# A change to a kernel

A Trainium2 kernel in raw Bass. Each change is traced through the code before it is run; then its result is given, and at the end why.

## The inputs

From the reference program:

~~~python
D_MODEL = 1024
BATCH = 1
SEQ = 512
DEPTH = 2
RMS_EPS = 1e-6
L2_EPS = 1e-6
CHUNK = 64
CONV_K = 4
GDN_HEADS = 4
GDN_DK = 128
GDN_DV = 128
HGRN_HEADS = 4
HGRN_DK = 128
HGRN_DV = 128
RET_HEADS = 4
RET_DK = D_MODEL // RET_HEADS
RET_DV = 2 * RET_DK
ROPE_BASE = 10000.0
N_GROUPS = 4
EXPERTS_PER_GROUP = 4
N_EXPERTS = N_GROUPS * EXPERTS_PER_GROUP
D_EXPERT = 256
TOP_K_INNER = 2
N_EVEN = (DEPTH + 1) // 2
N_ODD = DEPTH // 2
GDN_QK_W = GDN_HEADS * GDN_DK
GDN_V_W = GDN_HEADS * GDN_DV
GDN_CONV_W = 2 * GDN_QK_W + GDN_V_W
HGRN_K_W = HGRN_HEADS * HGRN_DK
HGRN_V_W = HGRN_HEADS * HGRN_DV
EVEN_SPLITS = (GDN_CONV_W, GDN_V_W, GDN_HEADS, GDN_HEADS, HGRN_K_W, HGRN_K_W, HGRN_V_W, HGRN_V_W)
EVEN_IN = sum(EVEN_SPLITS)
EVEN_MIX_W = GDN_V_W + HGRN_V_W
RET_QK_W = RET_HEADS * RET_DK
RET_V_W = RET_HEADS * RET_DV
ODD_SPLITS = (RET_QK_W, RET_QK_W, RET_V_W, RET_V_W)
ODD_IN = sum(ODD_SPLITS)
ODD_MIX_W = RET_V_W
kernel_name = 'hybrid_gdn_hgrn2_retnet_hmoe'
def setup_inputs(seed: int = 0) -> dict:
    key = jax.random.key(seed)
    ks = jax.random.split(key, 24)
    f32 = jnp.float32
    def normal(k, shape, scale):
        return scale * jax.random.normal(k, shape, f32)
    def gain(k, shape):
        return 1.0 + 0.02 * jax.random.normal(k, shape, f32)
    dt = jnp.exp(jax.random.uniform(ks[6], (N_EVEN, GDN_HEADS), f32, math.log(1e-3), math.log(1e-1)))
    return {
        'x': normal(ks[0], (BATCH, SEQ, D_MODEL), 1.0),
        'norm_mix_w': gain(ks[1], (DEPTH, D_MODEL)),
        'norm_ffn_w': gain(ks[2], (DEPTH, D_MODEL)),
        'even_w_in': normal(ks[3], (N_EVEN, D_MODEL, EVEN_IN), D_MODEL ** -0.5),
        'gdn_conv_w': normal(ks[4], (N_EVEN, CONV_K, GDN_CONV_W), CONV_K ** -0.5),
        'gdn_a_log': jnp.log(jax.random.uniform(ks[5], (N_EVEN, GDN_HEADS), f32, 1.0, 16.0)),
        'gdn_dt_bias': dt + jnp.log(-jnp.expm1(-dt)),
        'gdn_norm_w': gain(ks[7], (N_EVEN, GDN_DV)),
        'hgrn_lb_logits': normal(ks[8], (DEPTH + 1, HGRN_K_W), 0.1),
        'hgrn_norm_w': gain(ks[9], (N_EVEN, HGRN_DV)),
        'even_w_out': normal(ks[10], (N_EVEN, EVEN_MIX_W, D_MODEL), EVEN_MIX_W ** -0.5),
        'odd_w_in': normal(ks[11], (N_ODD, D_MODEL, ODD_IN), D_MODEL ** -0.5),
        'ret_norm_w': gain(ks[12], (N_ODD, RET_DV)),
        'odd_w_out': normal(ks[13], (N_ODD, ODD_MIX_W, D_MODEL), ODD_MIX_W ** -0.5),
        'router_c_w': normal(ks[14], (DEPTH, D_MODEL, N_GROUPS), D_MODEL ** -0.5),
        'router_c_b': normal(ks[15], (DEPTH, N_GROUPS), 0.01),
        'router_f_w': normal(ks[16], (DEPTH, D_MODEL, N_EXPERTS), D_MODEL ** -0.5),
        'router_f_b': normal(ks[17], (DEPTH, N_EXPERTS), 0.01),
        'moe_w_gate_up': normal(ks[18], (DEPTH, N_EXPERTS, D_MODEL, 2 * D_EXPERT), D_MODEL ** -0.5),
        'moe_w_down': normal(ks[19], (DEPTH, N_EXPERTS, D_EXPERT, D_MODEL), D_EXPERT ** -0.5),
        'final_norm_w': gain(ks[20], (D_MODEL,)),
    }
def setup_inputs(seed=0):
    import zlib
    import numpy as np
    out = dict(_drawn_inputs(seed))
    spreads = {}
    factors = {'hgrn_lb_logits': 8.0,
     'ret_norm_w': 4.38,
     'router_c_b': 4.778,
     'router_f_b': 4.415,
     'final_norm_w': 2.957}
    for name, (base, spread) in spreads.items():
        noise = np.random.default_rng([zlib.crc32(name.encode()), seed]).standard_normal(out[name].shape)
        drawn = base * np.exp(spread * noise) if base else spread * noise
        out[name] = jnp.asarray(drawn.astype(out[name].dtype))
    for name, factor in factors.items():
        out[name] = (out[name] * factor).astype(out[name].dtype)
    return out
~~~

## The kernel

This version passes the check below. Parts that the changes do not touch are left out, as marked.

~~~python
from contextlib import ExitStack
import concourse.bass as bass
from concourse import mybir
import numpy as np
F32 = mybir.dt.float32
F32R = mybir.dt.float32r
I32 = mybir.dt.int32
I8 = mybir.dt.int8
BF16 = mybir.dt.bfloat16
U32 = mybir.dt.uint32
ALU = mybir.AluOpType
ACT = mybir.ActivationFunctionType
AX = mybir.AxisListType
P = 128
SEQ = 512
DM = 1024
NT = SEQ // P
KD = DM // P
NH = 4
# ... lines 20 to 24 left out
NE = 16
NG = 4
EPG = 4
# ... lines 28 to 33 left out
SLOT_TILES = NE + 7
EMPTY = 4096.0
LEVELS = (1, 2, 4, 8, 16, 32)
DVE_LO = range(26, 36)
# ... lines 38 to 47 left out
MOE_PIECE = (4 * 10, 4 * 26 + 6 * NE)
# ... lines 49 to 65 left out
def dve_splits_at(step):
    k = step[0]
    if k == "part" and step[1] == 7:
        at = splits_at(step) if step[3][0] > 0 else {0: [first_piece(7) + 2], 1: [first_piece(7) + 3]}.get(step[2], [])
    elif k == "piece" or k == "part" and step[3][0] == 0:
        at = [first_piece(step[1]) + step[2] + 2]
    else:
        at = []
    return [i for i in at if i in DVE_LO]
def raw_slot(i):
    for m in MOE_PIECE:
# ... lines 77 to 88 left out
def rot_index(db):
    return [b for b, (_, w, _) in enumerate(BLOCKS) if isinstance(w, tuple) and w[0] in ("rq", "rk")].index(db)
def rotary(i):
    if any(m <= i < m + 6 * NE for m in MOE_PIECE):
        return False
    which = BLOCKS[i // 4 if i < MOE_PIECE[0] else (i - 6 * NE) // 4][1]
# ... lines 95 to 97 left out
    return "dve" if kind.endswith("out") or isinstance(which, tuple) and which[0] != "rg" else "act"
def evac_count(db, t):
    return 4 * sum(evac_engine(b) == evac_engine(db) for b in range(db)) + t + 1
# ... lines 101 to 107 stand in the diff
    return {0: (0,), 1: (1, 2), 3: (3, 4), 5: (5, 6)}.get(c, ())
def schedule():
    s = [("norm", 0)]
# ... lines 111 to 115 left out
    def part(db, kp, *ts):
        return ("part", db, kp, ts)
# ... lines 118 to 129 left out
    s += [part(4, 0, 2, 3), ("X", 0), ("X", 1), part(4, 1, 0, 1), ("M", 0), ("M", 1)]
# ... lines 131 to 236 left out
def build(nc, a, out):
    ctx = ExitStack()
    with ctx:
# ... lines 240 to 248 left out
        X = sb("x", [P, NT, DM])
        HTH = sb("hT_hi", [P, KD, SEQ], F32R)
        HTL = sb("hT_lo", [P, KD, SEQ], F32R)
# ... lines 252 to 256 left out
        small = sb("small", [P, 420])
        wba_h = sb("wba_hi", [P, KD, 8], F32R)
        wba_l = sb("wba_lo", [P, KD, 8], F32R)
        S = sb("state", [P, 512])
# ... lines 261 to 266 left out
        idx = sb("slot_rows", [P, 2, SLOT_TILES], I32)
        cur = sb("cur_rows", [P, 4], U32)
        eid = sb("overflow_expert", [1, 8], I32)
        ps = ctx.enter_context(nc.psum_tensor("ps", [P, 8, 512], F32))
        def reg(off, n):
            return ar[:, off:off + n]
        def rounded(off, n):
            return ar_r[:, off:off + n]
        def v3(ap, k):
            return ap.rearrange("p (k n) -> p k n", k=k)
        ss = small[:, 0:4]
        ms = small[:, 4:8]
        rs = small[:, 8:12]
        mhalf, phalf = small[:, 12:28], small[:, 28:44]
        onec = small[:, 412:413]
# ... lines 282 to 359 left out
        def hrow(T):
            return reg(4096 + 1024 * T if T < 2 else 9216 + 1024 * (T - 2), 1024)
        def wb(n):
            return ps[:, 0:2, :].rearrange("p b n -> p (b n)") if n == 0 else reg(6144, 1024)
# ... lines 364 to 376 left out
        def s_(name):
            if name not in SEM:
                SEM[name] = sem(name)
            return SEM[name]
# ... lines 381 to 460 left out
        class Line:
# ... lines 462 to 471 left out
            def read(self, ins, name):
                assert SIDE[SIDE_AT[name]][1] == self.who, name
                assert SIDE_READ[name] == self.reads + 1, (name, SIDE_READ[name], self.reads)
                self.reads += 1
# ... lines 476 to 481 stand in the diff
            pair = ap.rearrange("p x (b u) -> p x b u", u=2 * s)
            return pair[:, :, :, 0:s], pair[:, :, :, s:2 * s]
        def level_made(n, pr):
            return 2 * n + pr + 1
        def cols(T, w=P):
            return slice(T * w, T * w + w)
        def mm3(dst, lh, ll, rh, rl, first, last):
            nc.tensor.matmul(dst, lh, rh, start=first, stop=False)
# ... lines 490 to 499 left out
        RO = 12288
        def bf(off, n):
# ... lines 502 to 516 stand in the diff
        above = v3(reg(RO + 1064, 48), NE)
        ovc, ovx, onesrow = (reg(RO + 1112 + 18 * n, NE + 1) for n in range(3))
        ovt = reg(RO + 1166, NE)
        slotf = reg(RO + 1182, 8)
        slots_u, slotA, slotB = (reg(RO + n, 8).bitcast(U32) for n in (1190, 1198, 2554))
        rw = v3(reg(RO + 1206, 160), 8)
        iotas = reg(RO + 1366, 43 + SLOT_TILES + P)
# ... lines 524 to 537 stand in the diff
        nw = reg(RO + 2554 + 8, KD)
        w12 = small[:, 404:412]
        def overflow_flag(eng, l):
# ... lines 541 to 558 left out
        def _(sp):
            def load_x(T):
                sp.dma_start(X[:, T, :], a["x"][0].rearrange("(T p) d -> T p d", p=P)[T]).then_inc(s_(f"x_loaded{T}"), 16)
# ... lines 562 to 604 left out
            after = MOE_PIECE[0] + 6 * NE
# ... lines 606 to 621 left out
        def _(pool):
            L = Line(pool, "pool")
            def lo(i):
                if i >= NPIECE or lo_by_dve(i):
                    return
                pool.wait_ge(hi_done, i + 1)
                wait_spl_free(pool, i)
                pool.tensor_tensor(columns_of(i, wl[:, i % NSPL, :, :]), raw_columns(i), columns_of(i, wh[:, i % NSPL, :, :]).bitcast(F32),
                                   ALU.subtract).then_inc(lo_pool, 1)
            def first_lo(n):
                if n == 0:
                    for i in range(3):
                        lo(i)
            def rsqrt(dst, src, n, ready, count, on):
                pool.wait_ge(ready, count)
                pool.tensor_tensor(dst, src, mhalf[:, 0:n], ALU.pow).then_inc(on, 1)
            def norm_scale(n, T):
                pool.wait_ge(s_("norm_ss"), 4 * n + T + 1)
                L(pool.tensor_scalar(ms[:, T:T + 1], ss[:, T:T + 1], EPS, None, ALU.add))
                pool.tensor_tensor(rs[:, T:T + 1], ms[:, T:T + 1], mhalf[:, 0:1], ALU.pow).then_inc(s_("norm_r"), 1)
            def carry():
                pool.tensor_tensor(gate_cell[:, :], mhalf[:, 0:1], mhalf[:, 0:1], ALU.add)
            def moe(l):
                m = MOE_PIECE[l]
                last_row = pool.to_reg(SEQ - 1)
                last_pair_row = pool.to_reg(2 * SEQ - 1)
                pool.wait_ge(s_("rows_known"), l + 1)
# ... lines 649 to 651 left out
                def gather(par):
                    pool.indirect_dma_start(out=xg[:, par, :], out_offset=None, in_=hs_dram[l],
                                            in_offset=bass.IndirectOffsetOnAxis(ap=idx[:, 0, par:par + 1].bitcast(U32), axis=0),
# ... lines 655 to 660 stand in the diff
                    col = it * 2 + (2 + par)
                    col = slice(col, col + 1) if isinstance(col, int) else bass.ds(col, 1)
                    pool.tensor_copy(cur[:, par:par + 1], idx[:, 0, col].bitcast(U32)).then_inc(G, 1)
# ... lines 664 to 667 left out
                def scatter(it, par, g):
                    col = it * 2 + par
                    col = slice(col, col + 1) if isinstance(col, int) else bass.ds(col, 1)
                    pool.tensor_copy(cur[:, 2 + par:3 + par], idx[:, 1, col].bitcast(U32)).then_inc(G, 1)
                    pool.wait_ge(G, g)
# ... lines 673 to 680 left out
                for par in range(2):
                    gather_ahead(0, par)
                    pool.wait_ge(G, 32 * l + par + 1)
                    gather_now(0, par)
                def two_experts(it):
                    for par in range(2):
                        gather_ahead(it + 1, par)
                        pool.wait_ge(G, it * 4 + (32 * l + 2 * par + 3))
# ... lines 689 to 731 left out
            for step in SCHEDULE:
                if step[0] in ("piece", "part", "rows"):
                    for i in splits_at(step):
                        lo(i)
# ... lines 736 to 739 left out
                elif step[0] == "outnorm":
                    lo(first_piece(step[2]) + 5)
# ... lines 742 to 749 left out
                elif step[0] == "onorm":
                    w, Ts = step[1:]
                    n = len(Ts)
                    rsqrt(ors[:, 4 * Ts[0]:4 * Ts[0] + 4 * n], oss[:, 4 * Ts[0]:4 * Ts[0] + 4 * n], 4 * n, s_("o_ms"),
                          onorm_count(w, Ts), s_("o_r"))
                elif step[0] == "evac" and BLOCKS[step[1]][1] and isinstance(BLOCKS[step[1]][1], tuple) and BLOCKS[step[1]][1][0] == "rg":
# ... lines 756 to 762 stand in the diff
            A = Line(act, "act")
            dense_reads = [0]
            def hi(i):
# ... lines 766 to 773 left out
            def consts():
                act.wait_ge(s_("consts_loaded"), 16 * 10)
                A(act.activation(wba_h[:, :, :], wba_raw, ACT.Copy), s_("consts_split"))
                act.wait_ge(s_("lb_args"), 1)
                A(act.activation(lbt[:, 0:12], lbt[:, 0:12], ACT.Exp), s_("consts_split"))
            def square(n, T):
                act.wait_ge(*x_ready(n, T))
                A(act.activation(squares(n), X[:, T, :], ACT.Square, scale=DM ** -0.5, accum_out=ss[:, T:T + 1]), s_("norm_ss"))
            def transposed(n, T):
                for g in range(2):
                    name = ("hT", n, T, g)
                    tile_is_ready(act, name)
                    A(act.activation(HTH[:, 4 * g:4 * g + 4, cols(T)], v3(tile(name), 4), ACT.Copy), s_("hT_hi_made"))
# ... lines 787 to 806 left out
            def outnorm(l, db):
                n = 2 * l + 1
                def store(T):
                    if T < NT - 1:
                        act.wait_ge(s_("h_ready"), h_count(n, T))
                    act.dma_start(hs_dram[l].rearrange("(T p) d -> T p d", p=P)[T], hrow(T)).then_inc(s_(f"h_stored{T // 2}"), 16)
# ... lines 813 to 823 left out
                act.wait_ge(s_("norm_w_applied"), 2 * l + 2)
                act.wait_ge(s_("norm_r"), 4 * n + NT)
# ... lines 826 to 828 left out
            def load_wb(n):
                act.dma_start(wb(n), NORM_W[n].rearrange("(a n) -> a n", a=1).broadcast_to([P, DM])).then_inc(s_("wb_loaded"), 16)
# ... lines 831 to 898 left out
            def evac(db, ts_=tuple(range(4))):
# ... lines 900 to 944 left out
                elif kind == "odd_in":
                    nm, h = which
                    if nm in ("rq", "rk"):
                        half_of = rq_half if nm == "rq" else rk_half
                        for hh in range(2):
                            for c in range(2):
                                act.wait_ge(s_("rot_full"), 4 * rot_index(db) + 2 * hh + c + 1)
                                A(act.activation(half_of(hh, c, 0), rot_temp(hh, c), ACT.Copy), s_("rot_hi"))
                    elif nm == "rv":
                        if h > 0:
                            tile_is_ready(act, ("ro", h - 1, NT - 1))
                        for t in range(4):
                            src = dense_tile(db, t)
                            A(act.activation(rv_half(t, 0), src, ACT.Copy), s_("rv_hi"))
                    else:
                        act.wait_ge(s_("rot_ready"), 4 * (h // 2) + 4)
                        for t in range(4):
# ... lines 962 to 965 left out
                            A(act.activation(gt[:, t % 2, :], src, ACT.Silu), rd)
            def ro(h):
                for T in range(NT):
                    name = ("ro", h, T)
                    tile_is_ready(act, name)
                    A(act.activation(Y1[:, T, h * RDV:(h + 1) * RDV], tile(name), ACT.Copy))
                    if T == 0 and h > 0:
                        act.wait_ge(s_("ro_r"), h)
# ... lines 974 to 983 stand in the diff
                    act.activation(sg[:, par, :], ps[:, par, 0:FE], ACT.Silu).then_inc(s_("silu_done"), 1)
                xT_hi(l, 0, 0)
                hi(m + 4)
# ... lines 987 to 1027 left out
                with act.If(n > 0):
                    with act.Fori(0, 7) as j:
# ... lines 1030 to 1033 left out
                        act.activation(sg[:, 0, :], ps[:, 0, 0:FE], ACT.Silu).then_inc(s_(f"ov_silu{l}"), 1)
# ... lines 1035 to 1049 left out
            for step in SCHEDULE:
# ... lines 1051 to 1081 left out
                elif k == "X":
# ... lines 1083 to 1099 left out
                elif k == "evac":
                    if step[1] in (8, 24):
# ... lines 1102 to 1104 left out
                        for dst, src in ((Lst, a["c_Lst"]), (iotas, a["c_iota"]),
                                         (bias[:, 0:4], a["router_c_b"][l].rearrange("(a n) -> a n", a=1).broadcast_to([P, 4])),
                                         (bias[:, 4:20], a["router_f_b"][l].rearrange("(a n) -> a n", a=1).broadcast_to([P, NE])),
# ... lines 1108 to 1114 stand in the diff
                        evac(step[1])
                elif k == "yT":
                    yT(*step[1:])
# ... lines 1118 to 1124 left out
                elif k == "moe":
                    hi(MOE_PIECE[step[1]] + 3)
                    moe(step[1])
        @block.vector
        def _(dve):
            D = Line(dve, "dve")
            tt, ts, stt = dve.tensor_tensor, dve.tensor_scalar, dve.scalar_tensor_tensor
            def consts():
# ... lines 1133 to 1139 left out
                D(tt(v3(lbt[:, 0:12], 3), v3(lb3, 3), bc_m(lbs[:, 0:4], 3), ALU.subtract), s_("lb_args"))
# ... lines 1141 to 1153 left out
            def norm(n):
# ... lines 1155 to 1162 left out
                for T in range(NT):
# ... lines 1164 to 1168 left out
                    dve.wait_ge(s_("norm_r"), 4 * n + T + 1)
# ... lines 1170 to 1176 left out
            def scaled(l, T):
                n = 2 * l + 1
                dve.wait_ge(s_("norm_r"), 4 * n + T + 1)
                D(stt(hrow(T), X[:, T, :], rs[:, T:T + 1], wb(n), ALU.mult, ALU.mult), s_("h_ready"))
            def outnorm(l, db):
                c0 = BLOCKS[db][2]
                def add(T):
                    dve.wait_ge(dense_ready, 4 * db + T + 1)
                    x = X[:, T, c0:c0 + 512]
# ... lines 1186 to 1188 left out
                D(tt(rw, rw, nw.unsqueeze(2).broadcast_to([P, KD, 20]), ALU.mult), s_("norm_w_applied"))
                D(dve.tensor_copy(Lst_b, Lst))
                D(dve.memset(ones_b, 1.0))
                D(dve.memset(onesrow, 1.0))
                D(dve.memset(ovc[:, 0:1], 0.0))
                D(dve.memset(any80[:, 64:80], 0.0))
# ... lines 1195 to 1197 left out
                add(1)
                dve.wait_ge(s_("wb_loaded"), 16 * (2 * l + 1))
                scaled(l, 0)
# ... lines 1201 to 1211 stand in the diff
                    dve.wait_ge(s_("hT_hi_made"), hT_hi_count(nm))
                    hi, lo = (x[:, 4 * g:4 * g + 4, cols(T)] for x in ((HTH2, HTL2) if name[0:3] == ("yT", 1, 0) else (HTH, HTL)))
                    if name[0:2] == ("yT", 0):
                        D.read(stt(lo, v3(tile(nm), 4), head_w[:, g:g + 1], hi.bitcast(F32), ALU.mult, ALU.subtract), nm)
                    else:
                        D.read(tt(lo, v3(tile(nm), 4), hi.bitcast(F32), ALU.subtract), nm)
            def gate_inputs():
                tile_is_ready(dve, "ba_tok")
                t = v3(tile("ba_tok")[:, 0:64], 8)
                for n in range(2):
                    D(tt(v3(zsp, 8)[half(n), :, :], t[half(n), :, 4 + 2 * n:6 + 2 * n], bc_m(dtb[half(n), 2 * n:2 * n + 2], 8), ALU.add))
                D(dve.tensor_copy(v3(beta, 8)[half(0), :, :], t[half(0), :, 0:2]))
                D.read(dve.tensor_copy(v3(beta, 8)[half(1), :, :], t[half(1), :, 2:4]), "ba_tok")
                D(ts(spt, zsp, -1.0, None, ALU.mult))
                D(tt(esp, zsp, spt, ALU.max), s_("z_ready"))
            def bc_b(ap, n=CH):
                return ap.unsqueeze(2).broadcast_to([P, ap.shape[1], n])
            def of(g, n=8):
                return slice(n * g, n * g + n)
            def q_sums():
                tile_is_ready(dve, "nq")
                D.read(ts(qss, tile("nq")[:, 0:16], EPS, None, ALU.add), "nq")
                D(dve.reciprocal(rq2, qss), s_("qk_sums"))
            def k_sums():
                tile_is_ready(dve, "nk")
                D.read(ts(kss, tile("nk")[:, 0:16], EPS, None, ALU.add), "nk")
# ... lines 1238 to 1317 left out
            def oscale(w, Ts):
                dve.wait_ge(s_("o_r"), onorm_count(w, Ts))
# ... lines 1320 to 1328 left out
            def of_pair(ap, pr):
# ... lines 1330 to 1365 left out
            def lo(i):
                dve.wait_ge(hi_done, i + 1)
                wait_spl_free(dve, i)
                tt(wl[:, i % NSPL, :, :], raw_at(i), wh[:, i % NSPL, :, :].bitcast(F32), ALU.subtract).then_inc(lo_dve, 1)
            def dense_read_by_act(db, t):
                dve.wait_ge(dense_read["act"], evac_count(db, t))
            def evac(db, ts_=tuple(range(4))):
# ... lines 1373 to 1418 left out
                elif kind == "odd_in" and which[0] == "rv":
                    for t in range(4):
                        dve.wait_ge(s_("rv_hi"), 4 * which[1] + t + 1)
                        D(tt(rv_half(t, 1), ps[:, t, :], rv_half(t, 0).bitcast(F32), ALU.subtract), dense_read["dve"])
                elif kind == "odd_in" and which[0] == "rg":
                    h = which[1]
                    dve.wait_ge(s_("ro_r"), h + 1)
                    for t in range(4):
                        dense_read_by_act(db, t)
                        y = Y1[:, t, h * RDV:(h + 1) * RDV]
                        D(stt(y, y, ors[:, t:t + 1], gt[:, t % 2, :], ALU.mult, ALU.mult))
                        D(tt(y, y, rnw, ALU.mult), s_("g_used"))
                elif kind.endswith("out"):
                    for t in range(4):
                        dve.wait_ge(dense_ready, 4 * db + t + 1)
                        x = X[:, t, c0:c0 + 512]
                        D(tt(x, x, ps[:, t, :], ALU.add), dense_read["dve"])
            def score(h):
# ... lines 1437 to 1439 left out
                for J in range(NT):
# ... lines 1441 to 1443 left out
                    D(tt(hi, sc, DH[:, 0:n], ALU.mult))
                    D(tt(t, sc, DH[:, 0:n], ALU.mult))
                    D.read(tt(rat_half(J, 1), t, hi.bitcast(F32), ALU.subtract), ("sc", h, J))
# ... lines 1447 to 1497 stand in the diff
                D(tt(slotv, slotv, over, ALU.add))
                D(tt(sl8, oh, slotv.unsqueeze(2).broadcast_to([P, 4, 2, NE]), ALU.mult))
                D(dve.tensor_reduce(slotf, sl8.rearrange("p T j e -> p (T j) e"), AX.X, ALU.add))
                D(dve.tensor_copy(slots_u, slotf))
            def overflow_hot():
                n7 = SLOT_TILES - NE
# ... lines 1504 to 1511 stand in the diff
            def overflow_rows(l):
                dve.wait_ge(s_("r_rows"), 2 * l + 2)
                slot_rows(over_at, slice(NE, SLOT_TILES), None)
                D(tt(v3(cmp7, 7), bc_m(ovx[:, 1:NE + 1], 7), iota8[:, 0:7].unsqueeze(2).broadcast_to([P, 7, 16]), ALU.is_le))
                D(dve.tensor_reduce(eidf[:, 0:7], v3(cmp7, 7), AX.X, ALU.add))
                D(ts(eidf[:, 0:7], eidf[:, 0:7], float(NE - 1), None, ALU.min))
                D(dve.tensor_copy(eidf[:, 7:8], ovx[:, NE:NE + 1]))
                D(dve.tensor_copy(eid[:, :], eidf[0:1, :]), s_("slots_known"))
            def pair_weights(l):
                dve.wait_ge(s_("r_exp"), 2 * l + 2)
                D(dve.tensor_reduce(gp, r_a, AX.X, ALU.add))
                D(ts(mx, ed, 1.0, None, ALU.add))
                D(tt(gp, gp, mx, ALU.mult))
                w = v3(w12, 4)
                D(dve.reciprocal(w[:, :, 0], gp))
                D(tt(w[:, :, 1], w[:, :, 0], ed, ALU.mult))
            def xT_lo(l, e, par):
                for g in range(2):
                    dve.wait_ge(s_("xT_hi"), e * 2 + (32 * l + g + 1))
                    tt(HTL[:, 2 * par + g, :], ps[:, 4 + g, :], HTH[:, 2 * par + g, :].bitcast(F32), ALU.subtract).then_inc(s_("xT_lo"), 1)
            def moe(l):
                m = MOE_PIECE[l]
                route(l)
                def lo_in(n, it=0):
                    dve.wait_ge(hi_done, it * 12 + (n + 1))
                    tt(wl[:, n % NSPL, :, :], raw_at(in_turn(n, it)), wh[:, n % NSPL, :, :].bitcast(F32),
                       ALU.subtract).then_inc(lo_dve, 1)
                def gated(E, par):
# ... lines 1540 to 1547 stand in the diff
                lo_in(m + 5)
                xT_lo(l, 1, 1)
                lo_in(m + 6)
# ... lines 1551 to 1553 left out
                def expert(it, par):
# ... lines 1555 to 1558 left out
                    tt(HTL[:, 4 + par, 0:256], ps[:, 6, 0:256], HTH[:, 4 + par, 0:256].bitcast(F32), ALU.subtract)\
                        .then_inc(s_("aT_lo"), 1)
                    if not last or par == 0:
                        for j in (3, 4, 5, 6):
                            lo_in(b + j, it)
# ... lines 1564 to 1566 left out
                        lo_in(b + 7, it)
                        if not last:
                            lo_in(b + 8, it)
# ... lines 1570 to 1582 left out
            dve.memset(onec, 1.0).then_inc(s_("one_row_set"), 1)
# ... lines 1584 to 1651 left out
        def _(pe):
            mm = nc.tensor.matmul
# ... lines 1654 to 1687 left out
            def rawT(l, half, T):
                pe.wait_ge(dense_read["dve"], evac_count((8, 24)[l] + half, T))
                t = open_tile(("xT", l, half, T))
                for j in range(4):
                    c = 512 * half + P * j
                    ins = tr(t[:, cols(j)], X[:, T, c:c + P], ident[:, :])
                done(ins)
            def outnorm(l, db):
# ... lines 1696 to 1709 left out
                def logits(T, halves_of_row=(0, 1)):
                    for hf in halves_of_row:
                        if hf == 1:
# ... lines 1713 to 1719 stand in the diff
                rawT(l, 1, 0)
                finish(2)
                tile_is_read(pe, ("xT", l, 0, NT - 1))
                pe.wait_ge(s_("norm_w_applied"), 2 * l + 1)
                logits(0)
                rawT(l, 1, 1)
                finish(3, (2,))
# ... lines 1727 to 1736 stand in the diff
                        pe.wait_ge(s_("z_used"), 4 + T + 1)
                    else:
                        pe.wait_ge(s_("g_used"), 4 * (2 * kh + 1) + T + 1)
# ... lines 1740 to 1752 left out
            def ba_by_token():
                tile_is_read(pe, "ba")
                t = open_tile("ba_tok")
                for c in range(NC):
                    for n in range(2):
                        ins = mm(t[half(n), 8 * c:8 * c + 8], baT[:, CH * c:CH * c + CH], ident[0:8, 0:8], start=True, stop=True)
# ... lines 1759 to 1779 left out
            def piece(db, kp, part=tuple(range(NT))):
# ... lines 1781 to 1788 left out
                for t in part:
# ... lines 1790 to 1792 left out
                    for k2 in range(2):
                        k = 2 * kp + k2
                        first, last = kp == 0 and k2 == 0, kp == 3 and k2 == 1
# ... lines 1796 to 1887 left out
                tile_is_read(pe, ("X", g))
# ... lines 1889 to 2012 left out
            def ro(h):
                b = [b for b, x in enumerate(BLOCKS) if x[1] == ("rv", h)][0]
# ... lines 2015 to 2029 left out
            def warm(n):
                for _ in range(n):
                    mm(ps[:, 3, :], HTH[:, 7, 0:P], HTH[:, 6, :], start=True, stop=True)
            def slots_to_rows(dst, token, nobody, hot):
                mm(dst, ones_b, nobody, start=True, stop=False)
                for n in range(8):
                    if n % 4 == 0:
                        pe.wait_ge(s_("r_hot"), hot + n // 4 + 1)
                    ins = mm(dst, hotB[:, n, :], token[:, n, :], start=False, stop=n == 7)
                return ins
            def moe(l):
# ... lines 2041 to 2057 stand in the diff
                    return n % NSPL
                def gate_up(par, j, n, it=0):
                    sl = split_ready(n, it)
# ... lines 2061 to 2068 left out
                warm(4)
# ... lines 2070 to 2077 left out
                pe.wait_ge(s_("r_hot"), 4 * l + 4)
                slots_to_rows(over_at, hotO, empty[:, 2 * NE - SLOT_TILES:SLOT_TILES], 4 * l + 2).then_inc(s_("r_rows"), 1)
# ... lines 2080 to 2207 left out
def shape_constants():
    i = np.arange(P)
    same = i[:, None] // CH == i[None, :] // CH
    c = {"c_ident": np.eye(P), "c_U": same & (i[:, None] <= i[None, :])}
    row, col = i[:, None] % CH, np.arange(CH)[None, :]
    b16 = row // 16 == col // 16
    c["c_gm"] = np.stack([row <= col, b16 & (row < col), ~b16 & (row < col), row > col, row == col], 1)
    c["c_Lst"] = i[:, None] < i[None, :]
# ... lines 2216 to 2222 stand in the diff
    f = np.float32
    inv = f(1.0) / (f(10000.0) ** np.linspace(0.0, 1.0, RDK // 2, dtype=f))
    ang = (np.arange(SEQ, dtype=f)[None, :] * inv.astype(f)[:, None]).astype(f).astype(np.float64)
    c["c_cos"], c["c_sin"] = np.cos(ang), np.sin(ang)
    lg = np.log(1.0 - 2.0 ** (-5.0 - np.arange(NH)))
    rel = np.arange(SEQ)[None, :] - i[:, None]
    c["c_decay"] = np.where(rel >= 0, np.exp(np.maximum(rel, 0) * lg[:, None, None]), 0.0) * RDK ** -0.5
    c = {k: np.ascontiguousarray(v, dtype=np.float32) for k, v in c.items()}
    j, i = np.arange(CH // 2)[None, :], i[:, None] % CH
    lv = [(i // (2 * s) == j // s) & (i % (2 * s) < s) for s in LEVELS]
    c["c_lv"] = np.ascontiguousarray(np.stack(lv, 1), dtype=np.float32)
# ... lines 2234 to 2237 left out
def kernel(**inputs):
# ... lines 2239 to 2242 left out
    for name, v in [(n, inputs[n]) for n in _INS] + sorted(shape_constants().items()):
        v = np.ascontiguousarray(v)
# ... lines 2245 to 2250 left out
~~~

## The check

Each version is built for the chip and then run in the instruction-level simulator with its race detector on. The run must end, and the outputs must be finite and agree with the reference within bounds. A version can fail by a data race, a semaphore race, a deadlock, NaN or inf, wrong values, a read of memory that it has not written, or a refusal by the build. The simulator fills memory that was never written with NaN and refuses most reads of bytes that still belong to an earlier tile.

## Change 1, to the kernel above

~~~diff
--- before.py
+++ after.py
@@ -101,7 +101,7 @@
 def h_count(n, T):
     return sum(NT - (m in (1, 3)) for m in range(n)) + T + 1
 def lo_by_dve(i):
-    return i in DVE_LO or any(m + 2 <= i < m + 6 * NE for m in MOE_PIECE)
+    return i in DVE_LO or any(m + 4 <= i < m + 6 * NE for m in MOE_PIECE)
 def lo_count(i):
     return sum(lo_by_dve(j) == lo_by_dve(i) for j in range(i + 1)) + 4 * lo_by_dve(i)
 def states_of(c):
@@ -476,6 +476,8 @@
                 self(ins, tile_read[self.who])
         def bc_h(ap, n=P):
             return ap.unsqueeze(2).broadcast_to([ap.shape[0], 4, n])
+        def bc_h8(ap):
+            return ap.unsqueeze(2).broadcast_to([P, 8, 4])
         def bc_m(ap, n=4):
             return ap.unsqueeze(1).broadcast_to([ap.shape[0], n, ap.shape[1]])
         def halves(ap, s):
@@ -502,15 +504,14 @@
             return reg(off, n // 2).bitcast(BF16)
         Lst = reg(RO, 128)
         Lst_b, ones_b = bf(RO + 128, 128), bf(RO + 192, 128)
-        lg = v3(reg(RO + 256, 80), 4)
+        logit = v3(reg(RO + 256, 80), 2)
         bias = reg(RO + 336, 20)
         any80 = bf(RO + 356, 80)
         cd = v3(reg(RO + 400, 16), 4)
-        ckey = v3(reg(RO + 416, 16), 4)
-        other = v3(reg(RO + 432, 16), 4)
         r_a = v3(reg(RO + 448, 16), 4)
-        mx, kmax, gp, ed, m1, m2 = (reg(RO + 464 + 4 * n, 4) for n in range(6))
-        fm, fd, fkey = (v3(reg(RO + 488 + 64 * n, 64), 4) for n in range(3))
+        mx, gp, ed = (reg(RO + 464 + 4 * n, 4) for n in range(3))
+        top = v3(reg(RO + 476, 8), 4)
+        ahead, rank, ranked = reg(RO + 2576, 160), reg(RO + 2736, 80), reg(RO + 2816, 64)
         oh = reg(RO + 680, 128).rearrange("p (T j e) -> p T j e", T=4, j=2)
         sl8 = reg(RO + 808, 128).rearrange("p (T j e) -> p T j e", T=4, j=2)
         over, slotv = (v3(reg(RO + 936 + 64 * n, 64), 4) for n in range(2))
@@ -524,14 +525,15 @@
         iota8, offs16, limits, past16 = iotas[:, 0:8], iotas[:, 8:24], iotas[:, 24:27], iotas[:, 27:43]
         iotaA, iotaB = iotas[:, 43:43 + SLOT_TILES], iotas[:, 43 + SLOT_TILES:43 + SLOT_TILES + P]
         tokv = reg(RO + 1560, 16)
-        first = reg(RO + 1576, NE)
+        beaten_by = reg(RO + 1576, NE)
         hitA = v3(bf(RO + 1592, 8 * (SLOT_TILES - NE)), 8)
         hotA = v3(bf(RO + 1684, 16 * NE), 8)
         hotO = v3(bf(RO + 1812, 16 * (SLOT_TILES - NE)), 8)
         hotB = v3(bf(RO + 1868, 8 * P), 8)
         empty = bf(RO + 2500, 2 * NE)
         logits_at = ps[:, 0:2, 0:40].rearrange("p b (t c) -> p t b c", t=2)
-        rows_at, over_at = ps[:, 2, 0:2 * NE], ps[:, 7, P:P + 2 * (SLOT_TILES - NE)]
+        rows_at, over_at = ps[:, 7, 0:2 * NE], ps[:, 7, P:P + 2 * (SLOT_TILES - NE)]
+        place_at = ps[:, 2, 64:144]
         rowf = reg(RO + 2530, SLOT_TILES)
         eidf = reg(RO + 2380, 8)
         cmp7 = reg(RO + 2388, 112)
@@ -655,6 +657,8 @@
                                             bounds_check=last_row, oob_is_err=False).then_inc(s_(f"xg_loaded{par}"), 16)
                 gather(0)
                 gather(1)
+                lo(m + 2)
+                lo(m + 3)
                 G = s_("pool_moe")
                 def gather_ahead(it, par):
                     pool.wait_ge(s_("xT_ready"), it * 4 + (32 * l + 2 * par + 2))
@@ -756,7 +760,6 @@
                     h = BLOCKS[step[1]][1][1]
                     rsqrt(ors[:, 0:4], oss[:, 0:4], 4, s_("ro_ms"), h + 1, s_("ro_r"))
                 elif step[0] == "moe":
-                    lo(MOE_PIECE[step[1]] + 3)
                     moe(step[1])
         @block.scalar
         def _(act):
@@ -974,10 +977,11 @@
                     A.read(act.activation(tile(name), tile(name), ACT.Square, accum_out=oss[:, T:T + 1]), name)
             def moe(l):
                 m = MOE_PIECE[l]
-                act.wait_ge(s_("r_cexp"), l + 1)
+                act.wait_ge(s_("r_cexp"), 2 * l + 2)
                 A(act.activation(r_a, cd, ACT.Exp), s_("r_exp"))
                 act.wait_ge(s_("r_eexp"), l + 1)
                 A(act.activation(ed, ed, ACT.Exp), s_("r_exp"))
+                A(act.activation(small[:, 414:415], onec, ACT.Silu))
                 used = s_("moe_used")
                 def silu(E, par, count):
                     act.wait_ge(used, count)
@@ -1108,7 +1112,7 @@
                                          (rw[:, :, 0:4], a["router_c_w"][l].rearrange("(k p) c -> p k c", p=P)),
                                          (rw[:, :, 4:20], a["router_f_w"][l].rearrange("(k p) c -> p k c", p=P)),
                                          (nw, a["norm_ffn_w"][l].rearrange("(k p) -> p k", p=P)),
-                                         (tokv, a["c_tok"]), (first, a["c_first"])):
+                                         (tokv, a["c_tok"]), (beaten_by, a["c_beat"])):
                             with nc.allow_non_contiguous_dma(reason="one value of a norm weight per partition and block"):
                                 act.dma_start(dst, src).then_inc(s_("router_loaded"), 16)
                     if not BLOCKS[step[1]][0].endswith("out"):
@@ -1201,11 +1205,13 @@
                 add(2)
                 scaled(l, 1)
                 scaled(l, 2)
+                ranks(l, 0)
                 add(3)
+                D(tt(hrow(NT - 1), X[:, NT - 1, :], wb(2 * l + 1), ALU.mult), s_("norm_w_applied"))
                 name = ("xT", l, 1, NT - 1)
                 tile_is_ready(dve, name)
                 D.read(dve.tensor_copy(hTf[:, 4:8, cols(NT - 1)], v3(tile(name), 4)), name)
-                D(tt(hrow(NT - 1), X[:, NT - 1, :], wb(2 * l + 1), ALU.mult), s_("norm_w_applied"))
+                slots(l, 0)
             def lo_tiles(name, T):
                 for g in range(2):
                     nm = name + (g,)
@@ -1447,51 +1453,58 @@
             def ro(h):
                 tile_is_read(dve, ("ro", h, NT - 1))
                 D(ts(oss[:, 0:4], oss[:, 0:4], 1.0 / RDV, EPS, ALU.mult, ALU.add), s_("ro_ms"))
+            def ranks(l, G):
+                Ts = slice(2 * G, 2 * G + 2)
+                dve.wait_ge(s_("norm_r"), 4 * (2 * l + 1) + 2 * G + 2)
+                dve.wait_ge(s_("r_logits"), 2 * l + G + 1)
+                half_lg, half_rank = logit[:, G, :], rank[:, 40 * G:40 * G + 40]
+                raw_lg = sl8[:, Ts, :, :].rearrange("p T j e -> p T (j e)")[:, :, 0:20]
+                D(tt(raw_lg, logits_at[:, G, :, :], rs[:, Ts].unsqueeze(2).broadcast_to([P, 2, 20]), ALU.mult))
+                D(tt(v3(half_lg[:, 0:8], 2), raw_lg[:, :, 0:4], bc_m(bias[:, 0:4], 2), ALU.add))
+                D(tt(v3(half_lg[:, 8:40], 2), raw_lg[:, :, 4:20], bc_m(bias[:, 4:20], 2), ALU.add))
+                of4 = v3(half_lg, 10)
+                D(tt(ahead.rearrange("p (g i j) -> p g i j", i=4, j=4), of4.unsqueeze(2).broadcast_to([P, 10, 4, 4]),
+                     of4.unsqueeze(3).broadcast_to([P, 10, 4, 4]), ALU.subtract))
+                D(tt(v3(ahead, 10), v3(ahead, 10), bc_m(beaten_by, 10), ALU.is_gt))
+                D(dve.tensor_reduce(half_rank, v3(ahead, 40), AX.X, ALU.add))
+                among = v3(ranked, 4)[:, Ts, :]
+                D(stt(v3(ranked[:, 32 * G:32 * G + 32], 8), bc_h8(half_rank[:, 0:8]), 8.0, v3(half_rank[:, 8:40], 8), ALU.mult, ALU.add))
+                D(ts(any80[:, 32 * G:32 * G + 32], ranked[:, 32 * G:32 * G + 32], 1.0, None, ALU.is_le), s_("r_any"))
+                D(tt(oh[:, Ts, :, :], among.unsqueeze(2).broadcast_to([P, 2, 2, NE]),
+                     iota8[:, 0:2].unsqueeze(1).unsqueeze(3).broadcast_to([P, 2, 2, NE]), ALU.is_equal))
+            def slots(l, G):
+                Ts, n = slice(2 * G, 2 * G + 2), slice(4 * G, 4 * G + 4)
+                dve.wait_ge(s_("r_pos"), 2 * l + G + 1)
+                at = v3(place_at[:, 0:64], 4)[:, Ts, :]
+                D(tt(sl8[:, Ts, :, :], oh[:, Ts, :, :], at.unsqueeze(2).broadcast_to([P, 2, 2, NE]), ALU.mult))
+                D(dve.tensor_reduce(slotf[:, n], sl8[:, Ts, :, :].rearrange("p T j e -> p (T j) e"), AX.X, ALU.add))
+                D(tt(hotA[:, n, :].rearrange("p n (j e) -> p n j e", j=2),
+                     oh[:, Ts, :, :].rearrange("p T j e -> p (T j) e").unsqueeze(2).broadcast_to([P, 4, 2, NE]),
+                     tokv.rearrange("p (j n) -> p n j", j=2)[:, n, :].unsqueeze(3).broadcast_to([P, 4, 2, NE]), ALU.mult))
+                D(tt(hotB[:, n, :], iotaB.unsqueeze(1).broadcast_to([P, 4, P]), slotf[:, n].unsqueeze(2).broadcast_to([P, 4, P]), ALU.is_equal),
+                  s_("r_hot"))
             def route(l):
-                dve.wait_ge(s_("norm_r"), 4 * (2 * l + 1) + NT)
-                dve.wait_ge(s_("r_logits"), l + 1)
-                by_bank = lg.rearrange("p (t b) c -> p t b c", b=2)
-                D(tt(by_bank, logits_at, rs.rearrange("p (t b) -> p t b", b=2).unsqueeze(3).broadcast_to([P, 2, 2, 20]), ALU.mult))
-                D(tt(lg, lg, bc_m(bias), ALU.add))
-                c, f = lg[:, :, 0:4], lg[:, :, 4:20]
-                D(dve.tensor_reduce(mx, c, AX.X, ALU.max))
-                D(tt(cd, c, bc_h(mx, 4), ALU.subtract), s_("r_cexp"))
-                D(stt(ckey, cd, 0.0, bc_m(first[:, NE - 4:NE]), ALU.is_equal, ALU.mult))
-                D(dve.tensor_reduce(kmax, ckey, AX.X, ALU.max))
-                D(tt(other, ckey, bc_h(kmax, 4), ALU.is_lt))
-                D(stt(fm.rearrange("p T (g e) -> p T g e", g=4), other.unsqueeze(3).broadcast_to([P, 4, 4, 4]), -1e30,
-                      f.rearrange("p T (g e) -> p T g e", g=4), ALU.mult, ALU.add))
-                for j, m in enumerate((m1, m2)):
-                    D(dve.tensor_reduce(m, fm, AX.X, ALU.max))
-                    D(tt(fd, fm, bc_h(m, NE), ALU.subtract))
-                    D(stt(fkey, fd, 0.0, bc_m(first), ALU.is_equal, ALU.mult))
-                    D(dve.tensor_reduce(kmax, fkey, AX.X, ALU.max))
-                    D(tt(oh[:, :, j, :], fkey, bc_h(kmax, NE), ALU.is_equal))
-                    if j == 0:
-                        D(stt(fm, oh[:, :, 0, :], -2e30, fm, ALU.mult, ALU.add))
-                D(tt(v3(any80[:, 0:64], 4), oh[:, :, 0, :], oh[:, :, 1, :], ALU.add), s_("r_any"))
-                D(tt(ed, m2, m1, ALU.subtract), s_("r_eexp"))
-                for j in range(2):
-                    c, of_pair = slice(NE * j, NE * (j + 1)), tokv[:, 8 * j:8 * j + 8]
-                    D(tt(hotA[:, :, c], oh.rearrange("p T j e -> p (T j) e"), of_pair.unsqueeze(2).broadcast_to([P, 8, NE]), ALU.mult))
-                dve.wait_ge(s_("r_pos"), l + 1)
-                at, count = v3(ps[:, 7, 0:64], 4), ps[:, 7, 64:80]
-                D(tt(sl8, oh, at.unsqueeze(2).broadcast_to([P, 4, 2, NE]), ALU.mult))
-                D(dve.tensor_reduce(slotf, sl8.rearrange("p T j e -> p (T j) e"), AX.X, ALU.add))
-                for n in (0, 4):
-                    D(tt(hotB[:, n:n + 4, :], iotaB.unsqueeze(1).broadcast_to([P, 4, P]),
-                         slotf[:, n:n + 4].unsqueeze(2).broadcast_to([P, 4, P]), ALU.is_equal), s_("r_hot"))
+                ranks(l, 1)
+                slots(l, 1)
+                dve.wait_ge(s_("r_rows"), 2 * l + 1)
+                slot_rows(rows_at, slice(0, NE), s_("rows_known"))
+                for G in range(2):
+                    Ts, c = slice(2 * G, 2 * G + 2), v3(logit[:, G, 0:8], 2)
+                    D(dve.tensor_reduce(mx[:, Ts], c, AX.X, ALU.max))
+                    D(tt(cd[:, Ts, :], c, mx[:, Ts].unsqueeze(2).broadcast_to([P, 2, 4]), ALU.subtract), s_("r_cexp"))
+                    D(tt(sl8[:, Ts, :, :], oh[:, Ts, :, :], v3(logit[:, G, 8:40], 2).unsqueeze(2).broadcast_to([P, 2, 2, NE]), ALU.mult))
+                D(dve.tensor_reduce(top, sl8, AX.X, ALU.add))
+                D(tt(ed, top[:, :, 1], top[:, :, 0], ALU.subtract), s_("r_eexp"))
+                count = place_at[:, 64:80]
                 D(tt(above, count.unsqueeze(2).broadcast_to([P, NE, 3]), limits.unsqueeze(1).broadcast_to([P, NE, 3]), ALU.is_gt))
                 D(dve.tensor_reduce(ovc[:, 1:NE + 1], above, AX.X, ALU.add))
                 D(dve.tensor_tensor_scan(ovx, onesrow, ovc, 0.0, ALU.mult, ALU.add))
-                dve.wait_ge(s_("r_rows"), 2 * l + 1)
-                slot_rows(rows_at, slice(0, NE), s_("rows_known"))
             def slot_rows(found, c, on):
                 D(dve.tensor_reduce(rowf[:, c], v3(found, 2).rearrange("p j n -> p n j"), AX.X, ALU.add))
                 D(dve.tensor_copy(idx[:, 1, c], rowf[:, c]))
                 D(ts(idx[:, 0, c], idx[:, 1, c], 1, None, ALU.logical_shift_right), on)
             def overflow_slots(l):
-                at = v3(ps[:, 7, 0:64], 4)
+                at = v3(place_at[:, 0:64], 4)
                 D(stt(ovt, ovx[:, 0:NE], 128.0, past16, ALU.mult, ALU.add))
                 D(stt(over, at, 128.0, bc_m(ovt), ALU.is_ge, ALU.mult))
                 D(tt(slotv, at, bc_m(offs16), ALU.add))
@@ -1504,8 +1517,8 @@
                 D(ts(slotB, slots_u, P - 1, None, ALU.bitwise_and))
                 D(ts(slotA, slots_u, 7, None, ALU.logical_shift_right))
                 D(tt(hitA, iotaA[:, NE:SLOT_TILES].unsqueeze(1).broadcast_to([P, 8, n7]), slotA.unsqueeze(2).broadcast_to([P, 8, n7]), ALU.is_equal))
-                for j in range(2):
-                    D(tt(hotO[:, :, n7 * j:n7 * (j + 1)], hitA, tokv[:, 8 * j:8 * j + 8].unsqueeze(2).broadcast_to([P, 8, n7]), ALU.mult))
+                D(tt(hotO.rearrange("p n (j e) -> p n j e", j=2), hitA.unsqueeze(2).broadcast_to([P, 8, 2, n7]),
+                     tokv.rearrange("p (j n) -> p n j", j=2).unsqueeze(3).broadcast_to([P, 8, 2, n7]), ALU.mult))
                 for n in (0, 4):
                     D(tt(hotB[:, n:n + 4, :], iotaB.unsqueeze(1).broadcast_to([P, 4, P]),
                          slotB[:, n:n + 4].unsqueeze(2).broadcast_to([P, 4, P]), ALU.is_equal), s_("r_hot"))
@@ -1540,8 +1553,6 @@
                     dve.wait_ge(s_("silu_done"), E + 1)
                     tt(aact[:, par, :], sg[:, par, :], ps[:, par, FE:2 * FE], ALU.mult).then_inc(s_("act_done"), 1)
                 overflow_slots(l)
-                lo_in(m + 2)
-                lo_in(m + 3)
                 overflow_hot()
                 xT_lo(l, 0, 0)
                 lo_in(m + 4)
@@ -1713,7 +1724,7 @@
                             tile_is_read(pe, ("xT", l, 1, T))
                         for k in range(4 * hf, 4 * hf + 4):
                             ins = mm(logits_at[:, T // 2, T % 2, :], hTf[:, k, cols(T)], rw[:, k, :], start=k == 0, stop=k == KD - 1)
-                    if T == NT - 1 and halves_of_row[-1] == 1:
+                    if T in (1, NT - 1) and halves_of_row[-1] == 1:
                         ins.then_inc(s_("r_logits"), 1)
                 finish(0)
                 finish(1)
@@ -1727,10 +1738,22 @@
                 logits(1)
                 rawT(l, 1, 2)
                 finish(3, (3,))
+                places(l, 0)
                 logits(3, (0,))
+                rawT(l, 1, 3)
                 logits(2)
-                rawT(l, 1, 3)
                 logits(3, (1,))
+            def places(l, G):
+                c = slice(32 * G, 32 + 48 * G)
+                pe.wait_ge(s_("r_any"), 2 * l + G + 1)
+                mm(place_at[:, c], Lst_b, any80[:, c], start=True, stop=False)
+                for T in range(2 * G + 1 + G):
+                    first = max(2 * G, T + 1)
+                    after = slice(NE * first, c.stop)
+                    n = (c.stop - NE * first) // NE
+                    held = any80[:, NE * T:NE * T + NE].unsqueeze(1).broadcast_to([P, n, NE])
+                    ins = mm(v3(place_at[:, after], n), ones_b, held, start=False, stop=T == 2 * G + G)
+                ins.then_inc(s_("r_pos"), 1)
             def yT(l, kh, Ts):
                 for T in Ts:
                     if l == 0:
@@ -2041,17 +2064,12 @@
                 m = MOE_PIECE[l]
                 for t in range(4):
                     tile_is_read(pe, SIDE[SIDE_AT[("xT", l, 1, NT - 1)] - t][0])
-                pe.wait_ge(s_("r_any"), l + 1)
-                mm(ps[:, 7, 0:80], Lst_b, any80, start=True, stop=False)
-                for T in range(NT):
-                    held = any80[:, NE * T:NE * T + NE].unsqueeze(1).broadcast_to([P, NT - T, NE])
-                    ins = mm(v3(ps[:, 7, NE * (T + 1):80], NT - T), ones_b, held, start=False, stop=T == NT - 1)
-                ins.then_inc(s_("r_pos"), 1)
+                places(l, 1)
                 slots_to_rows(rows_at, hotA, empty, 4 * l).then_inc(s_("r_rows"), 1)
-                warm(14)
+                warm(10)
                 def split_ready(n, it):
                     pe.wait_ge(hi_done, it * 12 + (n + 1))
-                    if n < m + 2:
+                    if n < m + 4:
                         pe.wait_ge(lo_pool, lo_count(n))
                     else:
                         pe.wait_ge(lo_dve, it * 12 + lo_count(n))
@@ -2216,7 +2234,8 @@
     T, j = np.arange(NT), np.arange(2)
     pair_row, tile_row = 2 * i[:, None, None] + 0 * T[None, :, None] + j, 2 * P * T[None, :, None] - EMPTY + 0 * (i[:, None, None] + j)
     c["c_tok"] = np.concatenate([pair_row.reshape(P, 8), tile_row.reshape(P, 8)], 1)
-    c["c_first"] = np.broadcast_to(np.arange(NE, 0, -1), (P, NE))
+    j = np.arange(EPG)
+    c["c_beat"] = np.broadcast_to(np.where(j[None, :] < j[:, None], -np.finfo(np.float32).tiny, 0.0).reshape(-1), (P, NE))
     e = np.arange(NE)
     row = np.concatenate([np.arange(8), P * e, P * np.arange(1, 4), P * (NE - 1 - e), np.arange(SLOT_TILES), i])
     c["c_iota"] = np.broadcast_to(row, (P, row.size))
~~~

### Trace

1. Hunks in order.
- `lo_by_dve`: pieces m+2, m+3 go from DVE to Pool; `lo_count` follows.
- `bc_h8`: new broadcast to [P,8,4].
- Layout: `logit` [P,2,40] at RO+256, `top` at RO+476, and `ahead`, `rank`, `ranked` at RO+2576..2880.
- `beaten_by` replaces `first`. `rows_at` moves to bank 7, columns 0:32. `place_at` is bank 2, columns 64:144.
- Pool `moe`: `lo(m+2)`, `lo(m+3)` after the gathers; the `lo(m+3)` before `moe` is removed.
- ACT `moe`: `r_cexp` wait becomes 2l+2; a Silu writes `small[:,414:415]`. The load list takes `c_beat`.
- DVE `outnorm`: `ranks(l,0)`, the `hrow(3)` write moved earlier, `slots(l,0)`.
- DVE `ranks`, `slots`, `route` rewritten; `overflow_slots` reads `place_at`; `hotO` in one op; two `lo_in` removed.
- PE: `r_logits` at T=1 and T=3; `places(l,0)` in `outnorm`, `places(l,1)` in `moe`; `warm(10)`; `split_ready` limit m+4.
- `c_beat` constant.

2. Semaphore counts, l=0 (l=1 in brackets).
- `r_logits`: incremented after `logits(1)` and `logits(3,(1,))`, giving 1, 2 (3, 4). `ranks` waits 2l+G+1.
- `r_any` and `r_pos`: one per G, waits 2l+G+1.
- `r_cexp`: two per layer, ACT waits 2l+2.
- `r_hot`: `slots` twice plus `overflow_hot` twice is 4 per layer. `slots_to_rows` waits 4l+1 and 4l+2.
- `norm_r`: G=0 waits 4+2=6, covering `rs[:,0:2]`; G=1 waits 8.
Every wait equals its producer's count.

3. Do the lo counts still match? m=40, and `DVE_LO` holds 10 pieces. Before, `lo_count(42)` was 10+1+4=15. Now `lo_count(44)`=15 is the first DVE piece in `moe`, produced by `lo_in(m+4)`. On Pool, indices 0..43 less 10 give `lo_count(43)`=34. The removed `lo(m+3)` was a no-op, since `lo_by_dve(43)` was true, so no wait leaves with it. The removed `lo_in` calls waited on `hi_done` 43 and 44; Pool's `lo` waits on the same values. ACT issues `hi(m+3)` before its `moe`, so ACT's waits there on `r_cexp` and `r_eexp` do not hold Pool's `hi_done` wait. `wait_spl_free` is left out.

4. Is there a cycle in `outnorm`? DVE: `ranks(l,0)` needs `logits(1)`, then `add(3)`, then the xT(1,3) tile, then `r_pos`. PE: `logits(1)`, `rawT(1,2)` (needs `add(2)`, earlier than `ranks`), `finish(3,(3,))`, `places(l,0)` (needs `r_any` from `ranks`), `rawT(1,3)` (needs `add(3)`, which needs `finish(3,(3,))`). `logits(0)` needs `norm_w_applied` 2l+1, incremented ahead of `ranks`. Each wait points backwards, so no cycle shows. `finish` and ACT's part of `outnorm` are left out.

5. PSUM banks 0 and 1. `logits_at` is "p b (t c) -> p t b c", so `logits_at[:, T//2, T%2, :]` is bank T%2, columns 20·(T//2) onward. `ranks(l,0)` reads `logits_at[:,0,:,:]`, both banks, columns 0:20. PE next writes bank 1 in `logits(3,(0,))` and bank 0 in `logits(2)`. Both follow `places(l,0)`, whose `pe.wait_ge(r_any)` is met later in `ranks`. `start=True` on T=2 and T=3 clears bits and keeps data, as the Trainium skill's "PSUM — Partial Sum Buffer" states. T=3's group stays open on bank 1 while T=2 starts on bank 0, so its bits survive. The `r_any` wait closes this.

6. Bank 2, `places(l,0)`. c=0:32, T=0 only: `first`=1, `after`=16:32, n=1, stop at T=0. Tile 1 gets tile 0's totals. Bank 2 also holds the dense tile t=2. `add(2)` precedes `ranks(l,0)` on DVE, so `r_any` orders that read first, and `finish(3,(3,))` writes bank 3.

7. `places(l,1)`. c=32:80, range(4): T=0,1 give `first`=2, columns 32:80, n=3; T=2 gives 48:80; T=3 gives 64:80 with stop. Its `start=True` clears bank 2's bits, but columns 64:96 of G=0 keep their data for `overflow_slots`. Its own columns are all written by the first matmul, so the rest accumulate. Could it collide with the read of `at` in `slots(l,0)`? It waits `r_any` 2l+2, raised in `ranks(l,1)`, after `slots(l,0)`. `any80[:,64:80]` is set by the memset and both halves of 0:64 by `ranks`.

8. Later uses of banks 2 and 7. `rows_at` in bank 7 is written after the `tile_is_read` loop and read after `r_rows` 2l+1. `over_at` in the same bank follows `r_hot` 4l+4, later on DVE. DVE reads bank 2 in `count` and `overflow_slots` while PE runs `warm` on bank 3; `gate_up` writes what ACT reads at `ps[:, par]`. The printed banks are 0, 1, 3, 4, 5 and 6. The bank of the down projection is left out; it follows `act_done` and `aT_lo`, both after `overflow_slots` on DVE.

9. New SBUF words. `nw` ends at RO+2554+8+8 = RO+2570, so `ahead` at 2576 clears it. The new end is 12288+2880 = 15168 words. The size of `ar` and other users of those words are left out. `top` takes 476..484, after `ed` at 472..476. `sl8` is scratch for `raw_lg`, then rewritten in `slots` on the same `D` line. `logit` persists to `route`. `small[:,414:415]` lies past `onec` at 412, inside 420; `onec` is set at the start of DVE's program and ACT has since waited on DVE semaphores.

10. Shapes. `of4` is [P,10,4], and `ahead[g,i,j]` = x_j − x_i, 160 words. `bc_m(beaten_by,10)` is [P,10,16]. The reduce of `v3(ahead,40)` gives 40 ranks: 8 coarse (t,g), 32 fine (t,g,e). The `stt` pairs [P,8,4] with [P,8,4]. `hotA[:,n,:]` as (j e) has three free dims, matching both inputs. `top` [P,4,2] reduces `sl8` over e. Each PSUM-reading op has one PSUM input.

11. Values. Rank counts j with x_j − x_i > 0, or > −tiny for j<i, so a tie goes to the lower index. `ranked` = 8·coarse + fine is 0 or 1 only for the best two experts of the best group. `oh` picks 0 and 1; `any80` is their union. `top` sums one logit per slot, so `ed` = m2 − m1 as before. `tokv` as "(j n) -> n j" equals the old slices `8j:8j+8`.

12. Moved `hrow(3)` write. It now precedes the xT(1,3) wait and still increments `norm_w_applied` to 2l+2. `hrow(3)` is words 10240..11264; `wb(1)` is in SBUF at 6144. ACT's wait on `norm_w_applied` no longer implies that DVE's copy into `hTf` is done. What ACT does after that wait is left out; the printed lines show no shared bytes.

13. Weighing. Counts, order, banks, shapes and values close on the printed lines. Open points are the arena words 14864..15168 and the weakened ordering of step 12, neither shown faulty. The riskiest new access is PE's write into bank 2 during `outnorm`, beside DVE's reads of banks 0 to 3; `pe.wait_ge(s_("r_any"), 2 * l + G + 1)` closes it. The forecast is a pass, with a data race the likeliest alternative.

Verdict before the run: it passes the check (chance of passing: 66 in 100).

### Result

The version passed the check. It also gave the right result on a Trainium2 chip.

## Why change 1 passed

A near version failed with a data race:

~~~text
PsumBankConflict: PSUM bank conflict (core 0): DVE READ(ps) and the earlier PE WRITE(ps) both use PSUM bank 2, partitions 0-31, and nothing orders them: the earlier instruction is PE instruction #2308 and engine DVE is only synchronized with PE instructions through #2303.
Prior Instruction I-8578 :  PE Matmult out=[dt.float32@ps_set+1024:[[4096, 128], [1, 32]]] in=[dt.bfloat16@arena_set+28040:[[45056, 128], [1, 32]], dt.bfloat16@arena_set+28696:[[45056, 128], [1, 128]]] start_tensor_calc=False stop_tensor_calc=False tile_size=(128, 128) tile_position=(0, 0) 
[cut]
~~~

From that version to this one:

~~~diff
--- before.py
+++ after.py
@@ -533,5 +533,5 @@
         empty = bf(RO + 2500, 2 * NE)
         logits_at = ps[:, 0:2, 0:40].rearrange("p b (t c) -> p t b c", t=2)
-        rows_at, over_at = ps[:, 2, 0:2 * NE], ps[:, 7, P:P + 2 * (SLOT_TILES - NE)]
+        rows_at, over_at = ps[:, 7, 0:2 * NE], ps[:, 7, P:P + 2 * (SLOT_TILES - NE)]
         place_at = ps[:, 2, 64:144]
         rowf = reg(RO + 2530, SLOT_TILES)
~~~

The change puts `place_at` in PSUM bank 2, columns 64:144, and DVE reads it in `slots(l,1)` straight after `dve.wait_ge(s_("r_pos"), ...)`. On PE, `places(l, 1)` raises `r_pos` and `slots_to_rows(rows_at, ...)` follows at once. Its first matmul has no wait, and its first `r_hot` wait, 4l+1, was already met by `slots(l,0)`. So the first five writes to `rows_at` (the opening matmul and n = 0 to 3) are unordered with that DVE read; n = 4 waits for `r_hot` 4l+2, which `slots(l,1)` raises after it.

The rule stands in the message and in the Trainium skill's "PSUM — Partial Sum Buffer": two engines on one bank and quadrant collide even at disjoint columns. The near version kept `rows_at` at `ps[:, 2, 0:2 * NE]`. The message's PE write has offset 1024 (bank 2, column 0), 32 columns and `start_tensor_calc=False`, which fits an accumulating matmul of `slots_to_rows`. The DVE instruction is cut; the only bank 2 read that the printed DVE code makes between its waits for `r_pos` 2l+2 and `r_rows` 2l+1 is that of `at` in `slots(l,1)`, which fits an engine synchronized only through #2303.

The line `rows_at, over_at = ps[:, 7, 0:2 * NE], ...` keeps this version right. DVE first reads `rows_at` in bank 7 after `r_rows` 2l+1, and the `over_at` write waits for `r_hot` 4l+4, raised later on DVE. In the kernel before the change, `rows_at` in bank 2 was safe because the positions lived in bank 7.

The trace in hindsight. Step 8 covered the deciding line: `rows_at` in bank 7, ordered by `tile_is_read`, `r_rows` 2l+1 and `r_hot` 4l+4. It did not ask whether `slots_to_rows` overlaps the read of `at` in `slots(l,1)`, the pair that the bank move separates; step 13 ranked the `outnorm` write into bank 2 riskier. Steps 3, 4, 8, 9 and 12 rested partly on left-out lines (`wait_spl_free`, `finish`, the down projection's bank, the arena size, ACT's `outnorm`). The pass settles the arena words 14864..15168 and step 12's weakened ordering for the checker; the chip run gave the right result as well.

To carry over. When a change moves a PSUM result to another bank, list every other tensor in that bank and check whether PE writes it right after the increment that releases the DVE reader. Disjoint columns of one bank and quadrant do not separate two engines.
